# A change to a kernel

A Trainium2 kernel in Tile. Each change is traced through the code before it is run; then its result is given, and at the end why.

## The reference

~~~python
import math
import jax, jax.numpy as jnp
from jax import lax
import numpy as np
D_MODEL = 1024
BATCH = 1
SEQ = 256
DEPTH = 2
N_META = 16
N_MIXERS = 2
POOL_WINDOWS = (2, 4, 8, 16)
N_POOL_GROUPS = len(POOL_WINDOWS)
POOL_GROUP = D_MODEL // N_POOL_GROUPS
DIFF_HEAD_DIM = 64
DIFF_HEADS = D_MODEL // (2 * DIFF_HEAD_DIM)
D_FF = 256 * ((8 * D_MODEL // 3 + 255) // 256)
Q_BLOCK = 128
EPS = 1e-6
N_POOL_LAYERS = (DEPTH + 1) // 2
N_ATTN_LAYERS = DEPTH // 2
kernel_name = 'hybrid_pool_diffattn_macaron'
def rmsnorm(x, g):
    xf = x.astype(jnp.float32)
    y = xf * lax.rsqrt(jnp.mean(xf * xf, axis=-1, keepdims=True) + EPS)
    return (y * g.astype(jnp.float32)).astype(x.dtype)
def swiglu(h, w1, w3, w2):
    return (jax.nn.silu(h @ w1) * (h @ w3)) @ w2
def lambda_init_fn(layer_idx):
    return 0.8 - 0.6 * math.exp(-0.3 * layer_idx)
def causal_multiscale_pool(h, w, b, scale):
    bsz, L, D = h.shape
    hf = h.astype(jnp.float32)
    cs = jnp.pad(jnp.cumsum(hf, axis=1), ((0, 0), (1, 0), (0, 0)))
    hg = hf.reshape(bsz, L, N_POOL_GROUPS, POOL_GROUP)
    csg = cs.reshape(bsz, L + 1, N_POOL_GROUPS, POOL_GROUP)
    t = jnp.arange(L)
    pooled = []
    for g, win in enumerate(POOL_WINDOWS):
        lo = jnp.maximum(t + 1 - win, 0)
        cnt = (t + 1 - lo).astype(jnp.float32)
        pooled.append((csg[:, 1:, g] - csg[:, lo, g]) / cnt[None, :, None])
    pooled = jnp.stack(pooled, axis=2)
    diff = (pooled - hg).astype(h.dtype)
    y = jnp.einsum('blgc,gcd->blgd', diff, w) + b
    return y.reshape(bsz, L, D) * scale
def diff_attention(h, w_qkv, w_o, lq1, lk1, lq2, lk2, subln_g, lambda_init):
    bsz, L, D = h.shape
    H, d = DIFF_HEADS, DIFF_HEAD_DIM
    q, k, v = jnp.split(h @ w_qkv, 3, axis=-1)
    q = q.reshape(bsz, L, H, 2, d)
    k = k.reshape(bsz, L, H, 2, d)
    v = v.reshape(bsz, L, H, 2 * d)
    lam = (jnp.exp(jnp.sum(lq1.astype(jnp.float32) * lk1.astype(jnp.float32)))
           - jnp.exp(jnp.sum(lq2.astype(jnp.float32) * lk2.astype(jnp.float32)))
           + lambda_init)
    n_blk = -(-L // Q_BLOCK)
    Lp = n_blk * Q_BLOCK
    qb = jnp.pad(q, ((0, 0), (0, Lp - L), (0, 0), (0, 0), (0, 0)))
    qb = qb.reshape(bsz, n_blk, Q_BLOCK, H, 2, d).transpose(1, 0, 2, 3, 4, 5)
    key_pos = jnp.arange(L)
    neg = jnp.finfo(jnp.float32).min
    def block(args):
        qi, i = args
        s = jnp.einsum('bqhcd,bkhcd->bhcqk', qi, k).astype(jnp.float32) * (d ** -0.5)
        qpos = i * Q_BLOCK + jnp.arange(Q_BLOCK)
        mask = key_pos[None, :] <= qpos[:, None]
        p = jax.nn.softmax(jnp.where(mask, s, neg), axis=-1)
        a = p[:, :, 0] - lam * p[:, :, 1]
        return jnp.einsum('bhqk,bkhe->bqhe', a.astype(v.dtype), v)
    o = lax.map(block, (qb, jnp.arange(n_blk)))
    o = o.transpose(1, 0, 2, 3, 4).reshape(bsz, Lp, H, 2 * d)[:, :L]
    o = rmsnorm(o, subln_g) * (1.0 - lambda_init)
    return o.reshape(bsz, L, H * 2 * d) @ w_o
def setup_inputs(seed: int = 0) -> dict:
    key = jax.random.key(seed)
    ks = jax.random.split(key, 20)
    f32 = jnp.float32
    nrm = lambda k, s, sc: jax.random.normal(k, s, f32) * sc
    gain = lambda k, s: 1.0 + 0.02 * jax.random.normal(k, s, f32)
    NP, NA = N_POOL_LAYERS, N_ATTN_LAYERS
    return {
        'x': jax.random.normal(ks[0], (BATCH, SEQ, D_MODEL), f32),
        'meta_tokens': nrm(ks[1], (N_META, D_MODEL), 1.0),
        'ffn_norm_pre': gain(ks[2], (DEPTH, 2, D_MODEL)),
        'ffn_norm_post': gain(ks[3], (DEPTH, 2, D_MODEL)),
        'ffn_w1': nrm(ks[4], (DEPTH, 2, D_MODEL, D_FF), D_MODEL ** -0.5),
        'ffn_w3': nrm(ks[5], (DEPTH, 2, D_MODEL, D_FF), D_MODEL ** -0.5),
        'ffn_w2': nrm(ks[6], (DEPTH, 2, D_FF, D_MODEL), D_FF ** -0.5),
        'mix_norm_pre': gain(ks[7], (DEPTH, D_MODEL)),
        'mix_norm_post': gain(ks[8], (DEPTH, D_MODEL)),
        'pool_w': nrm(ks[9], (NP, N_POOL_GROUPS, POOL_GROUP, POOL_GROUP), POOL_GROUP ** -0.5),
        'pool_b': nrm(ks[10], (NP, N_POOL_GROUPS, POOL_GROUP), 0.01),
        'pool_scale': 1.0 + 0.1 * jax.random.normal(ks[11], (NP, D_MODEL), f32),
        'attn_w_qkv': nrm(ks[12], (NA, D_MODEL, 3 * D_MODEL), D_MODEL ** -0.5),
        'attn_w_o': nrm(ks[13], (NA, D_MODEL, D_MODEL), D_MODEL ** -0.5),
        'attn_lambda_q1': nrm(ks[14], (NA, DIFF_HEAD_DIM), 0.1),
        'attn_lambda_k1': nrm(ks[15], (NA, DIFF_HEAD_DIM), 0.1),
        'attn_lambda_q2': nrm(ks[16], (NA, DIFF_HEAD_DIM), 0.1),
        'attn_lambda_k2': nrm(ks[17], (NA, DIFF_HEAD_DIM), 0.1),
        'attn_subln': gain(ks[18], (NA, 2 * DIFF_HEAD_DIM)),
    }
def reference(x, meta_tokens, ffn_norm_pre, ffn_norm_post, ffn_w1, ffn_w3, ffn_w2,
              mix_norm_pre, mix_norm_post, pool_w, pool_b, pool_scale,
              attn_w_qkv, attn_w_o, attn_lambda_q1, attn_lambda_k1, attn_lambda_q2,
              attn_lambda_k2, attn_subln):
    bsz = x.shape[0]
    meta = jnp.broadcast_to(meta_tokens[None].astype(x.dtype), (bsz, N_META, x.shape[-1]))
    h = jnp.concatenate([meta, x], axis=1)
    for i in range(DEPTH):
        f = swiglu(rmsnorm(h, ffn_norm_pre[i, 0]), ffn_w1[i, 0], ffn_w3[i, 0], ffn_w2[i, 0])
        h = h + 0.5 * rmsnorm(f, ffn_norm_post[i, 0])
        hn = rmsnorm(h, mix_norm_pre[i])
        j = i // N_MIXERS
        if i % N_MIXERS == 0:
            m = causal_multiscale_pool(hn, pool_w[j], pool_b[j], pool_scale[j])
        else:
            m = diff_attention(hn, attn_w_qkv[j], attn_w_o[j], attn_lambda_q1[j],
                               attn_lambda_k1[j], attn_lambda_q2[j], attn_lambda_k2[j],
                               attn_subln[j], lambda_init_fn(i))
        h = h + rmsnorm(m, mix_norm_post[i])
        f = swiglu(rmsnorm(h, ffn_norm_pre[i, 1]), ffn_w1[i, 1], ffn_w3[i, 1], ffn_w2[i, 1])
        h = h + 0.5 * rmsnorm(f, ffn_norm_post[i, 1])
    return h[:, N_META:]
_drawn_inputs = setup_inputs
def setup_inputs(seed=0):
    import zlib
    import numpy as np
    out = dict(_drawn_inputs(seed))
    spreads = {}
    factors = {'ffn_norm_post': 3.119,
     'attn_lambda_q1': 200.0,
     'attn_subln': 200.0,
     'mix_norm_pre': 3.01,
     'mix_norm_post': 3.499}
    for name, (base, spread) in spreads.items():
        noise = np.random.default_rng([zlib.crc32(name.encode()), seed]).standard_normal(out[name].shape)
        drawn = base * np.exp(spread * noise) if base else spread * noise
        out[name] = __import__('jax').numpy.asarray(drawn.astype(out[name].dtype))
    for name, factor in factors.items():
        out[name] = (out[name] * factor).astype(out[name].dtype)
    return out
~~~

## The kernel

This version passes the check below. Parts that the changes do not touch are left out, as marked.

~~~python
import math
from contextlib import ExitStack
import concourse.bass as bass
import concourse.tile as tile
from concourse import mybir
from concourse._compat import with_exitstack
from concourse.masks import make_identity
F32 = mybir.dt.float32
F32R = mybir.dt.float32r
AF = mybir.ActivationFunctionType
ALU = mybir.AluOpType
ENG = mybir.EngineType
PSUM = bass.MemoryType.PSUM
P = 128
D = 1024
NK = D // P
NMETA = 16
SEQ = 256
L = NMETA + SEQ
FF = 2816
NB = FF // P
H = 8
HD = 64
EPS = 1e-6
WINDOWS = (2, 4, 8, 16)
NEG = -3.0e38
LAMBDA_INIT = 0.8 - 0.6 * math.exp(-0.3)
UNIT = 1024
W2_CUT = (8, 7, 7)
RAW_BUFS = 6
WT_BUFS = 8
SLACK = 1
EARLY = 3
AHEAD = 1
WARM = 3
ROT = 0
REFILL_POOL = (6, 7)
REFILL = [[0, 0, 0, 0, 1, 1, 2, 2]] * 5
C_FPRE, C_FPOST, C_MPRE, C_MPOST, C_PB, C_PS, C_SUB = 0, 32, 64, 80, 96, 104, 112
C_ALL = 113
class Weights:
    def __init__(self, nc, raw_pool, pool, units):
        self.nc, self.raw_pool, self.pool, self.units = nc, raw_pool, pool, units
        self.raws, self.parts = {}, {}
        self.loaded = self.highs = self.done = self.used = 0
    def _load(self):
        u = self.loaded
        src, n = self.units[u][:2]
        self.raws[u] = self.raw_pool.tile([P, UNIT], F32, tag="raw", name="raw")
        self.nc.sync.dma_start(out=self.raws[u][:, :n], in_=src)
        self.loaded += 1
    def load_ahead(self, upto=10 ** 9):
        while self.loaded < min(len(self.units), self.done + RAW_BUFS, upto):
            self._load()
    def _high(self):
        u = self.highs
        if u == len(self.units):
            return
        self.load_ahead()
        n = self.units[u][1]
        self.highs += 1
        if len(self.units[u]) > 2:
            self.nc.scalar.copy(out=self.units[u][2], in_=self.raws[u][:, :n])
            return
        hi = self.pool.tile([P, UNIT], F32R, tag="whi", name="whi", bufs=WT_BUFS + 1)
        self.nc.scalar.copy(out=hi[:, :n], in_=self.raws[u][:, :n])
        self.parts[u] = [hi, None]
    def split(self, count=1):
        for _ in range(count):
# ... lines 70 to 78 left out
            lo = self.pool.tile([P, UNIT], F32R, tag="wlo", name="wlo")
# ... lines 80 to 83 left out
    def take(self):
        while len(self.units[self.used]) > 2:
            self.used += 1
        u = self.used
        while self.done <= u:
            self.split()
        self.used += 1
        return self.parts.pop(u)
    def refill(self, limit=1, held=0):
        self.split(max(0, min(limit, self.used - held + WT_BUFS - SLACK - self.done)))
@with_exitstack
def trunk(ctx, tc, ht, w13a, w13b, w2t, w2n, wqkva, wqkv, wo, wp, vec, lamv, mask, band, fix, gpost, out):
    nc = tc.nc
    ctx.enter_context(tc.manual_schedule(engines={ENG.PE, ENG.Activation, ENG.DVE, ENG.SP}))
    const = ctx.enter_context(tc.tile_pool(name="const", bufs=1))
    act = ctx.enter_context(tc.tile_pool(name="act", bufs=1))
    raw_pool = ctx.enter_context(tc.tile_pool(name="raw", bufs=RAW_BUFS))
    wt = ctx.enter_context(tc.tile_pool(name="wt", bufs=WT_BUFS))
    tmp = ctx.enter_context(tc.tile_pool(name="tmp", bufs=2))
    units = []
    early = ExitStack()
    bands = early.enter_context(tc.tile_pool(name="bands", bufs=1, side="right")).tile([P, 4, 672], F32R, name="bands")
    def up_units(i, b):
        return [(w13b[i, b - 3, c], 1024) for c in range(2)]
    def ffn_units(i):
        units.extend((w13a[i, k], 768) for k in range(NK))
        for b in range(3, NB):
            units.extend(up_units(i, b))
            if i == 0 and b % 4 == 0 and b < 20:
                units.append((band[:, b // 4 - 1], 672, bands[:, b // 4 - 1]))
        for j in range(NK):
            at = 0
            for m in W2_CUT:
                units.append((w2t[i, j, :, at * P:(at + m) * P], m * P))
                at += m
# ... lines 119 to 131 left out
    h = [act.tile([P, L], F32, name=f"h{j}", tag=f"h{j}") for j in range(NK)]
    vt = const.tile([P, C_ALL], F32, name="vt")
# ... lines 134 to 137 left out
    ones = const.tile([P, P], F32, name="ones")
    nc.gpsimd.memset(ones, -0.5 / D)
    ones_e = const.tile([P, P], F32, name="ones_e")
    nc.gpsimd.memset(ones_e, -0.5 / P)
    eps_c = const.tile([P, 1], F32, name="eps_c")
    nc.gpsimd.memset(eps_c, EPS)
    zero_c = const.tile([P, 1], F32, name="zero_c")
    nc.gpsimd.memset(zero_c, 0.0)
    ident = const.tile([P, P], F32, name="ident")
    make_identity(nc, ident)
    dummy = const.tile([P, 1], F32, name="dummy")
    nc.scalar.activation(out=dummy, in_=eps_c, func=AF.Abs_reciprocal_sqrt)
    half = const.tile([P, 32], F32, name="half")
    pbs = const.tile([P, NK], F32, name="pbs")
    psg = const.tile([P, NK], F32, name="psg")
    subg = const.tile([P, 1], F32, name="subg")
    pbg = const.tile([P, NK], F32, name="pbg")
    fix_t = const.tile([P, 4, NMETA], F32, name="fix_t")
    nc.gpsimd.dma_start(out=fix_t, in_=fix)
    def mm3(out_ap, a, b, start, stop):
        nc.tensor.matmul(out_ap, lhsT=a[0], rhs=b[0], start=start, stop=False)
        nc.tensor.matmul(out_ap, lhsT=a[1], rhs=b[0], start=False, stop=False)
        nc.tensor.matmul(out_ap, lhsT=a[0], rhs=b[1], start=False, stop=stop)
    def wcol(parts, c, n=P):
        return parts[0][:, c:c + n], parts[1][:, c:c + n]
    def xcol(x, lo, hi):
        return x[0][:, lo:hi], x[1][:, lo:hi]
    def warm(bank, operand, count, n=256):
        idle = bank()
        for _ in range(count):
            nc.tensor.matmul(idle[:, :n], lhsT=operand[:, 0:P], rhs=operand[:, 0:n], start=True, stop=True)
    def newton(out, y, s, n, off):
        t = tmp.tile([P, L], F32, tag="nt", name="nt", bufs=1)[:, :n]
        nc.vector.tensor_tensor(t, y, y, ALU.mult)
        nc.vector.scalar_tensor_tensor(t, s, off, t, ALU.add, ALU.mult)
        nc.vector.scalar_tensor_tensor(out, t, 1.5, y, ALU.add, ALU.mult)
    def rsqrt_table(s, n, eps, tag, width=L):
        y = tmp.tile([P, width], F32, tag=f"ny{tag}", name="ny", bufs=1)[:, :n]
        nc.scalar.activation(out=y, in_=s, func=AF.Abs_reciprocal_sqrt, scale=-2.0, bias=eps_c if eps else zero_c)
        return y
    def rsqrt(s, n, eps, tag, width=L, ahead=None):
        y = rsqrt_table(s, n, eps, tag, width)
        if ahead is not None:
            table(ahead, y[:, 0:1])
        newton(y, y, s, n, -0.5 * EPS if eps else 0.0)
        return y
    def table(func, src):
        nc.scalar.activation(out=dummy, in_=src, func=func)
    class Residual:
        def __init__(self, post, gcol):
            self.post, self.g = post, gcol
            self.n = post.n if post else L
            self.sq = [None] * NK
            self.x = [None] * NK
            self.hi = [None] * NK
        def begin(self):
            n = self.n
            for j, (a, b) in enumerate(self.post.ab):
                t = tmp.tile([P, L], F32, tag="rt", name="rt")
                nc.vector.tensor_tensor(t[:, :n], b[:, :n], self.post.y, ALU.mult)
                self.hi[j] = act.tile([P, L], F32R, tag=f"xhi{j}", name="xhi")
                nc.vector.tensor_tensor(self.hi[j][:, :n], a[:, :n], t[:, :n], ALU.add)
            self.post.refine()
            self.product(0)
        def product(self, j):
            n = self.n
            t = tmp.tile([P, L], F32, tag="rt", name="rt")
            nc.vector.tensor_tensor(t[:, :n], self.post.bt[j][:, :n], self.post.r[:, :n], ALU.mult)
            self.t = t
        def tile(self, j):
            n, g = self.n, vt[:, self.g + j:self.g + j + 1]
            hj = h[j][:, :n]
            nc.vector.tensor_tensor(hj, hj, self.t[:, :n], ALU.add)
            hi = self.hi[j]
            if hi is None:
                hi = act.tile([P, L], F32R, tag=f"xhi{j}", name="xhi")
                nc.scalar.mul(out=hi[:, :n], in_=hj, mul=g)
            sq = tmp.tile([P, L], F32, tag="rsq", name="rsq", bufs=3)
            nc.scalar.activation(out=sq[:, :n], in_=hj, func=AF.Square)
            self.sq[j] = sq
            if j < NK - 1:
                self.product(j + 1)
            if j:
                self.square(j - 1)
            lo = act.tile([P, L], F32R, tag=f"xlo{j}", name="xlo")
            nc.vector.scalar_tensor_tensor(lo[:, :n], hj, g, hi[:, :n].bitcast(F32), ALU.mult, ALU.subtract)
            if j == NK - 1:
                self.square(j)
            self.x[j] = (hi, lo)
        def square(self, j):
            n = self.n
            if j == 0:
                return
            acc = tmp.tile([P, L], F32, tag="acc", name="acc")
            prev = self.sq[0] if j == 1 else self.acc
            nc.vector.tensor_tensor(acc[:, :n], prev[:, :n], self.sq[j][:, :n], ALU.add)
            self.acc = acc
    class Start(Residual):
        def begin(self):
            pass
        def tile(self, j):
            hi = act.tile([P, L], F32R, tag=f"xhi{j}", name="xhi")
            lo = act.tile([P, L], F32R, tag=f"xlo{j}", name="xlo")
            g = vt[:, self.g + j:self.g + j + 1]
            nc.scalar.mul(out=hi, in_=h[j], mul=g)
            nc.vector.scalar_tensor_tensor(lo, h[j], g, hi.bitcast(F32), ALU.mult, ALU.subtract)
            sq = tmp.tile([P, L], F32, tag="rsq", name="rsq", bufs=3)
            nc.scalar.activation(out=sq, in_=h[j], func=AF.Square)
            self.sq[j] = sq
            self.x[j] = (hi, lo)
            self.square(j)
    class Post:
        def __init__(self, n, gains, next_gain, ahead=AHEAD):
            self.n, self.gains, self.next, self.ahead, self.acc = n, gains, next_gain, ahead, None
            self.ab = []
            self.bt = [None] * NK
            self.sq = [None] * NK
        def first(self, j):
            if j >= self.ahead:
                return
            n, g = self.n, vt[:, self.next + j:self.next + j + 1]
            a = act.tile([P, L], F32, tag=f"xlo{j}", name="a")
            b = act.tile([P, L], F32, tag=f"xhi{j}", name="b")
            nc.scalar.mul(out=a[:, :n], in_=h[j][:, :n], mul=g)
            nc.scalar.mul(out=b[:, :n], in_=self.bt[j][:, :n], mul=g)
            self.ab.append((a, b))
        def scaled(self, j, y, bias=None):
            self.bt[j] = act.tile([P, L], F32, tag=f"bt{j}", name="bt")
            o, g = self.bt[j][:, :self.n], self.gains[:, j:j + 1]
            if bias is None:
                nc.scalar.mul(out=o, in_=y, mul=g)
            else:
                nc.scalar.activation(out=o, in_=y, func=AF.Identity, scale=g, bias=bias)
        def squared(self, j, y, scale=1.0, bias=0.0, add=True):
            n = self.n
            sq = tmp.tile([P, L], F32, tag="sq", name="sq", bufs=3)
            nc.scalar.activation(out=sq[:, :n], in_=y, func=AF.Square, scale=scale, bias=bias)
            self.sq[j] = sq
            if add and j < NK - 1:
                self.add(j)
        def add(self, j):
            n, sq = self.n, self.sq[j]
            if self.acc is None:
                self.acc = sq
            else:
                acc = tmp.tile([P, L], F32, tag="pacc", name="pacc")
                nc.vector.tensor_tensor(acc[:, :n], self.acc[:, :n], sq[:, :n], ALU.add)
                self.acc = acc
        def rms(self, bank, eps):
            n = self.n
            s = bank()
            nc.tensor.matmul(s[:, :n], lhsT=ones, rhs=self.acc[:, :n], start=True, stop=False)
            nc.tensor.matmul(s[:, :n], lhsT=ones, rhs=self.sq[NK - 1][:, :n], start=False, stop=True)
            self.s, self.off = s[:, :n], -0.5 * EPS if eps else 0.0
            self.y = rsqrt_table(self.s, n, eps, "r1")
        def refine(self):
            self.r = tmp.tile([P, L], F32, tag="r1", name="r1", bufs=1)
            newton(self.r[:, :self.n], self.y, self.s, self.n, self.off)
    def first_blocks(res, us, spans, sums, refill):
        parts = {}
        def go(k, pairs, start=False, stop=False):
            for a, x in pairs:
                for q, n in enumerate(spans):
                    nc.tensor.matmul(us[q][:, :n], lhsT=parts[k][a][:, q * P:(q + 1) * P], rhs=x[:, :n],
                                     start=start, stop=stop)
                start = False
        res.begin()
        ahead = sum(x is not None for x in res.hi)
        for k in range(ahead):
            parts[k] = w.take()
            go(k, [(0, res.hi[k]), (1, res.hi[k])], start=k == 0)
        for k in range(NK):
            res.tile(k)
            hi, lo = res.x[k]
            if k >= ahead:
                parts[k] = w.take()
                go(k, [(0, hi)], start=k == 0)
                if k == NK - 1:
                    sums()
                go(k, [(1, hi)])
            go(k, [(0, lo)], stop=k == NK - 1)
            w.refill(refill[k])
    class Gate:
        def __init__(self, n, r2, pool, per_block):
            self.n, self.r2, self.pool, self.per_block = n, r2, pool, per_block
            self.parts = {}
        def scale(self, u1):
            a = tmp.tile([P, L], F32, tag="ua", name="ua", bufs=3)
            nc.vector.tensor_tensor(a[:, :self.n], u1[:, :self.n], self.r2[:, :self.n], ALU.mult)
            return a
        def silu(self, a):
            self.s = a
            nc.scalar.activation(out=a[:, :self.n], in_=a[:, :self.n], func=AF.Silu)
            return a
        def product(self, b, s, u3):
            n, name = self.n, f"{b}" if self.per_block else ""
            bufs = 1 if self.per_block else 5
            nc.vector.tensor_tensor(s[:, :n], u3[:, :n], s[:, :n], ALU.mult)
            hi = self.pool.tile([P, n], F32R, tag="ghi" + name, name="ghi", bufs=bufs)
            lo = self.pool.tile([P, n], F32R, tag="glo" + name, name="glo", bufs=bufs)
            nc.scalar.copy(out=hi, in_=s[:, :n])
            self.parts[b] = (hi, lo)
            self.left = (lo, s, hi)
        def low(self):
            lo, s, hi = self.left
            nc.vector.tensor_tensor(lo, s[:, :self.n], hi.bitcast(F32), ALU.subtract)
        def group(self, us):
            ss = [self.silu(self.scale(us[2 * b])) for b in range(3)]
            left = []
            for b in range(3):
                self.product(b, ss[b], us[2 * b + 1])
                left.append(self.left)
            w.refill(1)
            for self.left in left:
                self.low()
            w.refill(1)
    def ffn(i, res, ps, post):
        n = L
        def bank():
            return ps.tile([P, 512], F32, tag="bank", name="bank")
        with tc.tile_pool(name=f"ffn{i}", bufs=1, reuse_waits="tile") as gp:
            us = [bank() for _ in range(6)]
            s2 = bank()
            first_blocks(res, us, [n] * 6,
                         lambda: nc.tensor.matmul(s2[:, :n], lhsT=ones, rhs=res.acc, start=True, stop=True), REFILL[i])
            r2 = rsqrt(s2[:, :n], n, True, "r2", ahead=AF.Silu)
            post.acc = tmp.tile([P, L], F32, tag="pacc", name="pacc")
            nc.vector.tensor_scalar(post.acc, s2[:, :n], -0.5 * EPS, -2.0 * EPS * D / P, ALU.add, ALU.mult)
            gate = Gate(n, r2, gp, True)
            gate.group(us)
            for b in range(3, NB):
                u1, u3 = bank(), bank()
                for c, u in enumerate((u1, u3)):
                    parts = w.take()
                    for k in range(NK):
                        mm3(u[:, :n], wcol(parts, k * P), res.x[k], k == 0, k == NK - 1)
                    if c == 0:
                        s = gate.silu(gate.scale(u1))
                        w.refill(2)
                    else:
                        gate.product(b, s, u3)
                        w.refill(1)
                        gate.low()
            table(AF.Abs_reciprocal_sqrt, gate.s[:, 0:1])
            for j in range(NK):
                y = bank()
                b = 0
                for q, m in enumerate(W2_CUT):
                    parts = w.take()
                    for o in range(m):
                        mm3(y[:, :n], wcol(parts, o * P), gate.parts[b], b == 0, b == NB - 1)
                        b += 1
                    if j < NK - 1 or q == 0:
                        w.refill(2)
                post.squared(j, y[:, :n])
                if j < NK - 1:
                    post.scaled(j, y[:, :n])
                    post.first(j)
            post.rms(bank, False)
            post.scaled(NK - 1, y[:, :n])
    def pool_mix(res, ps, post):
        def bank():
            return ps.tile([P, 512], F32, tag="bank", name="bank")
        tok = ((0, P), (P, 2 * P), (2 * P, L))
        rows = (P, P, NMETA)
        z = [[bank() for _ in rows] for _ in range(2)]
        sums = bank()[:, 0:3]
        idle = bank()
        nc.vector.memset(sums, 0.0)
        res.begin()
        def inner(g, kc):
            for ti, m in enumerate(rows):
                x = xcol(res.x[2 * g + kc], *tok[ti])
                mm3(z[g // 2][ti][:m, (g % 2) * 256:(g % 2 + 1) * 256], x,
                    wcol(parts, ((g % 2) * 2 + kc) * 256, 256), kc == 0, kc == 1)
        for j in range(NK):
            res.tile(j)
            if j % 4 == 0:
                parts = w.take()
            inner(j // 2, 0) if j % 2 == 0 else None
            if j == NK - 1:
                for ti, m in enumerate(rows):
                    nc.tensor.matmul(sums[:m, ti:ti + 1], lhsT=res.acc[:, tok[ti][0]:tok[ti][1]], rhs=ones[:, 0:1],
                                     start=True, stop=True)
            inner(j // 2, 1) if j % 2 else None
            warm(lambda: idle, parts[0], WARM)
        r2 = rsqrt(sums, 3, True, "rc", 3)
        warm(lambda: idle, parts[0], 24)
        with tc.tile_pool(name="poolw", bufs=1, reuse_waits="tile") as pw:
            zs = []
            for q in range(2):
                row = []
                for ti, m in enumerate(rows):
                    zhi = pw.tile([P, 512], F32R, tag=f"zhi{q}{ti}", name="zhi")
                    zlo = pw.tile([P, 512], F32R, tag=f"zlo{q}{ti}", name="zlo")
# ... lines 433 to 463 left out
    def attention(res, ap, mask_t, nlam, lam, bank_of):
        lam_t, lp, ls = lam
        def bank():
            return bank_of[0]()
        o_parts = [None] * H
        st = {}
        def evac_q(hh, q):
            qf = ap.tile([P, SEQ], F32, tag="qf", name="qf", bufs=3)
            nc.vector.tensor_tensor(qf, q[:, :SEQ], st["r2"][:, :SEQ], ALU.mult)
            st[hh] = {"q": qf}
        def evac_k(hh, k):
            kf = ap.tile([P, L], F32, tag="kf", name="kf", bufs=3)
            nc.vector.tensor_tensor(kf[:, NMETA:], k[:, :SEQ], st["r2"][:, :SEQ], ALU.mult)
            nc.vector.tensor_tensor(kf[:, :NMETA], k[:, SEQ:L], st["r2"][:, SEQ:L], ALU.mult)
            st[hh]["k"] = kf
        def evac_v(hh, v):
            vf = ap.tile([P, L], F32, tag="vf", name="vf", bufs=3)
            nc.scalar.copy(out=vf, in_=v[:, :L])
            st[hh]["v"] = vf
        def scores(hh):
            qf, kf = st[hh]["q"], st[hh]["k"]
            out_s = []
            for c in range(2):
                rows = slice(c * HD, (c + 1) * HD)
                b = bank()
                nc.tensor.matmul(b[:, 0:144], lhsT=qf[rows, :P], rhs=kf[rows, :144], start=True, stop=True)
                nc.tensor.matmul(b[:, 144:144 + L], lhsT=qf[rows, P:], rhs=kf[rows, :], start=True, stop=True)
                out_s.append(b)
            return out_s
        def vtrans(hh):
            vf = st[hh]["v"]
            b = bank()
            nc.tensor.transpose(b[:, 0:P], vf[:, 0:P], ident)
            nc.tensor.transpose(b[:, P:2 * P], vf[:, P:2 * P], ident)
            nc.tensor.transpose(b[:16, 2 * P:3 * P], vf[:, 2 * P:L], ident)
            vh = ap.tile([P, 3 * P], F32, tag="vh", name="vh", bufs=3)
            rc = st["rc"]
            for c, m in ((0, P), (1, P), (2, 16)):
                nc.scalar.mul(out=vh[:m, c * P:(c + 1) * P], in_=b[:m, c * P:(c + 1) * P], mul=rc[:m, c:c + 1])
            st[hh]["vh"] = vh
        def softmax_max(hh, sb):
            mx = ap.tile([P, 4], F32, tag="mx", name="mx")
            es = []
            for c in range(2):
                for i, (s, m, n) in enumerate(((sb[c][:, 0:144], mask_t[:, 128:L], 144), (sb[c][:, 144:144 + L], mask_t, L))):
                    t = ap.tile([P, n], F32, tag=f"sc{c}{i}", name="sc")
                    nc.vector.tensor_tensor_reduce(out=t, in0=s, in1=m, scale=1.0, scalar=NEG, op0=ALU.add, op1=ALU.max,
                                                   accum_out=mx[:, 2 * c + i:2 * c + i + 1])
                    es.append(t)
            nc.vector.tensor_scalar(mx, mx, -(HD ** -0.5), None, ALU.mult)
            st[hh]["es"] = (es, mx)
        def softmax_exp(hh):
            es, mx = st[hh]["es"]
            sm = ap.tile([P, 4], F32, tag="sm", name="sm")
            for q in range(4):
                nc.scalar.activation(out=es[q], in_=es[q], func=AF.Exp, scale=HD ** -0.5, bias=mx[:, q:q + 1],
                                     accum_out=sm[:, q:q + 1])
            st[hh]["sm"] = sm
        def softmax_mix(hh):
            es, sm = st[hh]["es"][0], st[hh]["sm"]
            nc.vector.reciprocal(sm, sm)
            at = []
            for i in range(2):
                nc.vector.tensor_scalar(es[2 + i], es[2 + i], sm[:, 2 + i:3 + i], nlam, ALU.mult, ALU.mult)
            for i, n in ((0, 144), (1, L)):
                a = ap.tile([P, n], F32, tag=f"a{i}", name="a", bufs=3)
                nc.vector.scalar_tensor_tensor(a, es[i], sm[:, i:i + 1], es[2 + i], ALU.mult, ALU.add)
                at.append(a)
            st[hh]["a"] = at
        def atrans(hh):
            a0, a1 = st[hh]["a"]
            b1, b2 = bank(), bank()
            nc.tensor.transpose(b1[:, 0:P], a0[:, 16:144], ident)
            nc.tensor.transpose(b1[:, P:2 * P], a1[:, 16:144], ident)
            nc.tensor.transpose(b1[:, 2 * P:3 * P], a1[:, 144:272], ident)
            nc.tensor.transpose(b2[:16, 0:P], a0[:, 0:16], ident)
            nc.tensor.transpose(b2[:16, P:2 * P], a1[:, 0:16], ident)
            at = ap.tile([P, 3 * P], F32, tag="at", name="at")
            am = ap.tile([16, 2 * P], F32, tag="am", name="am")
            nc.scalar.copy(out=at, in_=b1[:, 0:3 * P])
            nc.scalar.copy(out=am, in_=b2[:16, 0:2 * P])
            st[hh]["at"] = (at, am)
        def mix(hh):
            vh = st[hh]["vh"]
            at, am = st[hh]["at"]
            o = bank()
            nc.tensor.matmul(o[:, 0:256], lhsT=vh[:, 0:P], rhs=at[:, 0:256], start=True, stop=False)
            nc.tensor.matmul(o[:, P:256], lhsT=vh[:, P:2 * P], rhs=at[:, 256:384], start=False, stop=False)
            nc.tensor.matmul(o[:, 0:256], lhsT=vh[:16, 2 * P:3 * P], rhs=am, start=False, stop=True)
            sq = ap.tile([P, SEQ], F32, tag="osq", name="osq")
            nc.scalar.activation(out=sq, in_=o[:, :SEQ], func=AF.Square)
            st[hh]["o"] = (o, sq)
        def norm(hh):
            n = SEQ
            o, sq = st[hh]["o"]
            s = bank()
            nc.tensor.matmul(s[:, :n], lhsT=ones_e, rhs=sq, start=True, stop=True)
            y = ap.tile([P, SEQ], F32, tag="oy", name="oy")
            nc.scalar.activation(out=y, in_=s[:, :n], func=AF.Ln, scale=-2.0, bias=eps_c)
            nc.scalar.activation(out=y, in_=y, func=AF.Exp, scale=-0.5)
            st[hh]["n"] = (s, y)
        def scale_o(hh):
            n = SEQ
            o = st[hh]["o"][0]
            s, y = st[hh]["n"]
            newton(y, y, s[:, :n], n, -0.5 * EPS)
            of = ap.tile([P, SEQ], F32, tag="of", name="of")
            nc.vector.scalar_tensor_tensor(of, o[:, :SEQ], subg, y, ALU.mult, ALU.mult)
            hi = ap.tile([P, SEQ], F32R, tag=f"ohi{hh}", name="ohi", bufs=1)
            lo = ap.tile([P, SEQ], F32R, tag=f"olo{hh}", name="olo", bufs=1)
            nc.scalar.copy(out=hi, in_=of)
            nc.vector.tensor_tensor(lo, of, hi.bitcast(F32), ALU.subtract)
            o_parts[hh] = (hi, lo)
        us = [bank() for _ in range(6)]
        spans = [SEQ, L, L] * 2
        s2 = bank()
        nc.vector.memset(s2[:, 300:303], 0.0)
        def sums():
            nc.tensor.matmul(s2[:, :L], lhsT=ones, rhs=res.acc, start=True, stop=True)
            for ti, m in enumerate((P, P, NMETA)):
                nc.tensor.matmul(s2[:m, 300 + ti:301 + ti], lhsT=res.acc[:, ti * P:ti * P + m], rhs=ones[:, 0:1],
                                 start=True, stop=True)
        first_blocks(res, us, spans, sums, REFILL[3])
        st["r2"] = rsqrt(s2[:, :L], L, True, "r2")
        st["rc"] = rsqrt(s2[:, 300:303], 3, True, "rc", 3)
        nc.scalar.preload_act_table_set("natural_log_exp_and_others")
        nc.vector.tensor_tensor(lp, lam_t[:, 0::2, :], lam_t[:, 1::2, :], ALU.mult)
        nc.vector.tensor_reduce(ls, lp, mybir.AxisListType.X, ALU.add)
        nc.scalar.activation(out=ls, in_=ls, func=AF.Exp)
        nc.vector.tensor_tensor(nlam, ls[:, 1:2], ls[:, 0:1], ALU.subtract)
        nc.vector.tensor_scalar(nlam, nlam, -LAMBDA_INIT, None, ALU.add)
        for hh in range(2):
            evac_q(hh, us[3 * hh])
            evac_k(hh, us[3 * hh + 1])
            evac_v(hh, us[3 * hh + 2])
        def project(c):
            n = SEQ if c == 0 else L
            b = bank()
            parts = w.take()
            for k in range(NK):
                mm3(b[:, :n], wcol(parts, k * P), xcol(res.x[k], 0, n), k == 0, k == NK - 1)
            return b
        evac_q(2, project(0))
        w.refill(1)
        evac_k(2, project(1))
        sb = scores(0)
# ... lines 610 to 616 left out
        softmax_exp(1)
        w.refill(1)
        softmax_mix(0)
        sb = scores(2)
        vtrans(2)
        softmax_max(2, sb)
        w.refill(2)
        softmax_exp(2)
        softmax_mix(1)
        mixed = {3: (0,), 4: (1,), 5: (2, 3), 6: (4,), 7: (5,)}
        ready = ()
        for hh in range(3, H):
# ... lines 629 to 631 left out
            evac_q(hh, q)
            w.refill(1)
            softmax_mix(hh - 1)
            evac_k(hh, project(1))
            if hh == H - 1:
                for _ in range(ROT):
                    bank()
            ready = mixed[hh]
            for m in ready:
                atrans(m)
            w.refill(2)
            evac_v(hh, project(2))
            for m in ready:
# ... lines 645 to 655 left out
    def attn_out(o_parts, steps, pu, py, post, bank_of):
        atrans, mix, norm, scale_o = steps
        bank_of[0] = lambda: pu.tile([P, 512], F32, tag="u", name="u")
        n = SEQ
        ys, parts = [], []
        for j in range(4):
            ys.append(py.tile([P, 512], F32, tag="y", name="y"))
            parts.append(w.take())
        def heads(j, lo, hi):
            for hh in range(lo, hi):
                mm3(ys[j][:, :n], wcol(parts[j], hh * P), o_parts[hh], hh == 0, hh == H - 1)
        atrans(6)
# ... lines 668 to 678 left out
        for lo in (5, 6):
            for j in range(4):
                heads(j, lo, lo + 1)
        w.refill(2, held=4)
        for j in range(NK):
            if j >= 4:
                ys.append(py.tile([P, 512], F32, tag="y", name="y"))
# ... lines 686 to 689 left out
            if j < NK - 1:
                post.scaled(j, ys[j][:, :n])
                post.first(j)
                w.refill(1, held=max(0, 3 - j))
            if j == 5:
                table(AF.Abs_reciprocal_sqrt, post.bt[5][:, 0:1])
        post.rms(bank_of[0], True)
        post.scaled(NK - 1, ys[NK - 1][:, :n])
    def last_ffn(res, fp, pu, py):
        n = SEQ
        def ubank():
            return pu.tile([P, 512], F32, tag="u", name="u")
        def ybank():
            return py.tile([P, 512], F32, tag="y", name="y")
        gp = fp.tile([P, D], F32, name="gp")
        nc.sync.dma_start(out=gp, in_=gpost)
        us = [ubank() for _ in range(4)] + [ybank() for _ in range(2)]
        s2 = ybank()
        def sums():
            nc.tensor.matmul(s2[:, :n], lhsT=ones, rhs=res.acc[:, :n], start=True, stop=True)
            for t in range(2):
                nc.tensor.matmul(s2[:, 300 + t:301 + t], lhsT=res.acc[:, t * P:(t + 1) * P], rhs=ones[:, 0:1],
                                 start=True, stop=True)
        first_blocks(res, us, [n] * 6, sums, REFILL[4])
        r2 = rsqrt(s2[:, :n], n, True, "r2", ahead=AF.Silu)
        epsb = fp.tile([P, 2], F32, name="epsb")
        nc.vector.tensor_scalar(epsb, s2[:, 300:302], -0.5 * EPS, -2.0 * EPS, ALU.add, ALU.mult)
        gate = Gate(n, r2, fp, False)
        gate.group(us)
        gs = gate.parts
        hn = [fp.tile([P, D], F32, name=f"hn{t}", tag=f"hn{t}") for t in range(2)]
        def down(b):
            parts = w.take()
            g = gs.pop(b)
            for t in range(2):
                for d in range(2):
                    mm3(ys[t][d], xcol(g, t * P, (t + 1) * P), wcol(parts, d * 512, 512), b == 0, b == NB - 1)
        for b in range(3, NB):
            u1, u3 = ybank() if b == 3 else ubank(), ubank()
            for c, u in enumerate((u1, u3)):
                parts = w.take()
                for k in range(NK):
                    mm3(u[:, :n], wcol(parts, k * P), xcol(res.x[k], 0, n), k == 0, k == NK - 1)
                if c == 0:
                    s = gate.silu(gate.scale(u1))
                    w.refill(2)
                else:
                    gate.product(b, s, u3)
                    w.refill(1)
                    gate.low()
            if b == 3:
# ... lines 741 to 750 left out
        last = [(w.take(), gs.pop(b)) for b in range(NB - 3, NB)]
        for t in range(2):
            ms = fp.tile([P, 2], F32, tag="ms", name="ms", bufs=2)
            yg = fp.tile([P, D], F32, tag="yg", name="yg", bufs=2)
            junk = fp.tile([P, 512], F32, tag="junk", name="junk", bufs=2)
            o = fp.tile([P, D], F32, tag="o", name="o", bufs=2)
            for d in range(2):
                y = ys[t][d]
                for q, (parts, g) in enumerate(last):
                    mm3(y, xcol(g, t * P, (t + 1) * P), wcol(parts, d * 512, 512), False, q == 2)
                nc.scalar.activation(out=junk, in_=y, func=AF.Square, scale=1.0 / 32.0, accum_out=ms[:, d:d + 1])
                if d == 0:
                    part = fp.tile([P, 1], F32, tag="part", name="part", bufs=2)
                    nc.vector.tensor_tensor(part, ms[:, 0:1], epsb[:, t:t + 1], ALU.add)
                else:
                    v = fp.tile([P, 1], F32, tag="v", name="v", bufs=2)
                    r = fp.tile([P, 1], F32, tag="r", name="r", bufs=2)
                    q = fp.tile([P, 1], F32, tag="q", name="q", bufs=2)
                    nc.scalar.activation(out=r, in_=ms[:, 1:2], func=AF.Abs_reciprocal_sqrt, bias=part)
                    nc.vector.tensor_scalar(v, ms[:, 1:2], part, -0.5, ALU.add, ALU.mult)
                c = slice(d * 512, (d + 1) * 512)
                nc.vector.scalar_tensor_tensor(yg[:, c], y, 0.5, gp[:, c], ALU.mult, ALU.mult)
            nc.vector.scalar_tensor_tensor(q, r, r, v, ALU.mult, ALU.mult)
            nc.vector.scalar_tensor_tensor(r, q, 1.5, r, ALU.add, ALU.mult)
            for q, (c0, c1) in enumerate(((0, 512), (512, 768), (768, 1024))):
                nc.vector.scalar_tensor_tensor(o[:, c0:c1], yg[:, c0:c1], r, hn[t][:, c0:c1], ALU.mult, ALU.add)
                (nc.scalar if t and q == 1 else nc.sync).dma_start(out=out[t, :, c0:c1], in_=o[:, c0:c1])
    nc.vector.tensor_scalar(half, vt[:, C_FPOST:C_FPOST + 32], 0.5, None, ALU.mult)
    mp0, mp1 = C_MPOST, C_MPOST + NK
    with tc.tile_pool(name="ps", bufs=8, space=PSUM) as ps:
        warm(lambda: ps.tile([P, 512], F32, tag="bank", name="bank"), ones, 11, P)
        post = Post(L, half[:, 0:8], C_MPRE, 0)
        ffn(0, Start(None, C_FPRE), ps, post)
        nc.vector.tensor_tensor(pbs, vt[:, C_PB:C_PB + NK], vt[:, C_PS:C_PS + NK], ALU.mult)
        nc.vector.tensor_tensor(psg, vt[:, C_PS:C_PS + NK], vt[:, mp0:mp1], ALU.mult)
        nc.vector.tensor_tensor(pbg, pbs, vt[:, mp0:mp1], ALU.mult)
        nc.vector.tensor_scalar(subg, vt[:, C_SUB:C_SUB + 1], 1.0 - LAMBDA_INIT, None, ALU.mult)
        res = Residual(post, C_MPRE)
        post = Post(L, psg, C_FPRE + 8)
        pool_mix(res, ps, post)
        early.close()
        res = Residual(post, C_FPRE + 8)
        post = Post(L, half[:, 8:16], C_FPRE + 16)
        ffn(1, res, ps, post)
        res = Residual(post, C_FPRE + 16)
        post = Post(L, half[:, 16:24], C_MPRE + 8)
        ffn(2, res, ps, post)
        res = Residual(post, C_MPRE + 8)
        post = Post(SEQ, vt[:, mp1:mp1 + NK], C_FPRE + 24)
        late = ExitStack()
        ap = late.enter_context(tc.tile_pool(name="attn", bufs=2, reuse_waits="tile"))
        mask_t = ap.tile([P, L], F32, name="mask_t", bufs=1)
        nc.sync.dma_start(out=mask_t, in_=mask)
        lam_t = ap.tile([P, 4, HD], F32, name="lam_t", bufs=1)
        nc.sync.dma_start(out=lam_t, in_=lamv)
        lp = ap.tile([P, 2, HD], F32, name="lp", bufs=1)
        ls = ap.tile([P, 2], F32, name="ls", bufs=1)
        nlam = ap.tile([P, 1], F32, name="nlam", bufs=1)
        bank_of = [lambda: ps.tile([P, 512], F32, tag="bank", name="bank")]
        o_parts, steps = attention(res, ap, mask_t, nlam, (lam_t, lp, ls), bank_of)
    with tc.tile_pool(name="pu", bufs=4, space=PSUM, reuse_waits="tile") as pu, \
            tc.tile_pool(name="py", bufs=4, space=PSUM, reuse_waits="tile") as py:
        attn_out(o_parts, steps, pu, py, post, bank_of)
        late.close()
        with tc.tile_pool(name="ffn3", bufs=1, reuse_waits="tile") as fp:
            last_ffn(Residual(post, C_FPRE + 24), fp, pu, py)
def _layout(x, meta_tokens, ffn_norm_pre, ffn_norm_post, ffn_w1, ffn_w3, ffn_w2, mix_norm_pre, mix_norm_post,
            pool_w, pool_b, pool_scale, attn_w_qkv, attn_w_o, attn_lambda_q1, attn_lambda_k1, attn_lambda_q2,
# ... lines 819 to 821 left out
    def cols(a):
        return np.asarray(a).reshape(-1, P).T
# ... lines 824 to 857 left out
def kernel(**inputs):
# ... lines 859 to 865 left out
    for name, a in laid.items():
        arrays[f"in_{name}"] = a
        args.append(nc.dram_tensor(f"in_{name}", a.shape, mybir.dt.from_np(a.dtype), kind="ExternalInput").ap())
    args.append(nc.dram_tensor("out_0", (2, P, D), F32, kind="ExternalOutput").ap())
# ... lines 870 to 875 left out
~~~

## The check

Each version is built for the chip and then run in the instruction-level simulator with its race detector on. The run must end, and the outputs must be finite and agree with the reference within bounds. A version can fail by a data race, a semaphore race, a deadlock, NaN or inf, wrong values, a read of memory that it has not written, or a refusal by the build. The simulator fills memory that was never written with NaN and refuses most reads of bytes that still belong to an earlier tile. Tile gives a tile its slot at its first write; tiles of one tag take their slots in the order in which the code first writes them, while other ready work may be reordered; a deadlock over slots is found when the kernel is built.

## Change 1, to the kernel above

~~~diff
--- before.py
+++ after.py
@@ -31,9 +31,9 @@
 WT_BUFS = 8
 SLACK = 1
 EARLY = 3
-AHEAD = 1
+AHEAD = (0, 1, 1, 1, 1)
+ORDER = [(0, 1, 2, 3, 4, 5, 6, 7)] * 5
 WARM = 3
-ROT = 0
 REFILL_POOL = (6, 7)
 REFILL = [[0, 0, 0, 0, 1, 1, 2, 2]] * 5
 C_FPRE, C_FPOST, C_MPRE, C_MPOST, C_PB, C_PS, C_SUB = 0, 32, 64, 80, 96, 104, 112
@@ -186,8 +186,9 @@
     class Residual:
         def __init__(self, post, gcol):
             self.post, self.g = post, gcol
+            self.t = self.sq = None
             self.n = post.n if post else L
-            self.sq = [None] * NK
+            self.acc = None
             self.x = [None] * NK
             self.hi = [None] * NK
         def begin(self):
@@ -198,13 +199,14 @@
                 self.hi[j] = act.tile([P, L], F32R, tag=f"xhi{j}", name="xhi")
                 nc.vector.tensor_tensor(self.hi[j][:, :n], a[:, :n], t[:, :n], ALU.add)
             self.post.refine()
-            self.product(0)
         def product(self, j):
             n = self.n
             t = tmp.tile([P, L], F32, tag="rt", name="rt")
             nc.vector.tensor_tensor(t[:, :n], self.post.bt[j][:, :n], self.post.r[:, :n], ALU.mult)
             self.t = t
-        def tile(self, j):
+        def tile(self, j, after=None):
+            if self.t is None:
+                self.product(j)
             n, g = self.n, vt[:, self.g + j:self.g + j + 1]
             hj = h[j][:, :n]
             nc.vector.tensor_tensor(hj, hj, self.t[:, :n], ALU.add)
@@ -214,28 +216,28 @@
                 nc.scalar.mul(out=hi[:, :n], in_=hj, mul=g)
             sq = tmp.tile([P, L], F32, tag="rsq", name="rsq", bufs=3)
             nc.scalar.activation(out=sq[:, :n], in_=hj, func=AF.Square)
-            self.sq[j] = sq
-            if j < NK - 1:
-                self.product(j + 1)
-            if j:
-                self.square(j - 1)
+            self.t = None
+            if after is not None:
+                self.product(after)
+                self.flush()
+            self.sq = sq
             lo = act.tile([P, L], F32R, tag=f"xlo{j}", name="xlo")
             nc.vector.scalar_tensor_tensor(lo[:, :n], hj, g, hi[:, :n].bitcast(F32), ALU.mult, ALU.subtract)
-            if j == NK - 1:
-                self.square(j)
+            if after is None:
+                self.flush()
             self.x[j] = (hi, lo)
-        def square(self, j):
-            n = self.n
-            if j == 0:
+        def flush(self):
+            n, sq, self.sq = self.n, self.sq, None
+            if self.acc is None or sq is None:
+                self.acc = sq
                 return
             acc = tmp.tile([P, L], F32, tag="acc", name="acc")
-            prev = self.sq[0] if j == 1 else self.acc
-            nc.vector.tensor_tensor(acc[:, :n], prev[:, :n], self.sq[j][:, :n], ALU.add)
+            nc.vector.tensor_tensor(acc[:, :n], self.acc[:, :n], sq[:, :n], ALU.add)
             self.acc = acc
     class Start(Residual):
         def begin(self):
             pass
-        def tile(self, j):
+        def tile(self, j, after=None):
             hi = act.tile([P, L], F32R, tag=f"xhi{j}", name="xhi")
             lo = act.tile([P, L], F32R, tag=f"xlo{j}", name="xlo")
             g = vt[:, self.g + j:self.g + j + 1]
@@ -243,11 +245,11 @@
             nc.vector.scalar_tensor_tensor(lo, h[j], g, hi.bitcast(F32), ALU.mult, ALU.subtract)
             sq = tmp.tile([P, L], F32, tag="rsq", name="rsq", bufs=3)
             nc.scalar.activation(out=sq, in_=h[j], func=AF.Square)
-            self.sq[j] = sq
+            self.sq = sq
             self.x[j] = (hi, lo)
-            self.square(j)
+            self.flush()
     class Post:
-        def __init__(self, n, gains, next_gain, ahead=AHEAD):
+        def __init__(self, n, gains, next_gain, ahead):
             self.n, self.gains, self.next, self.ahead, self.acc = n, gains, next_gain, ahead, None
             self.ab = []
             self.bt = [None] * NK
@@ -293,7 +295,7 @@
         def refine(self):
             self.r = tmp.tile([P, L], F32, tag="r1", name="r1", bufs=1)
             newton(self.r[:, :self.n], self.y, self.s, self.n, self.off)
-    def first_blocks(res, us, spans, sums, refill):
+    def first_blocks(res, us, spans, sums, refill, order):
         parts = {}
         def go(k, pairs, start=False, stop=False):
             for a, x in pairs:
@@ -306,17 +308,20 @@
         for k in range(ahead):
             parts[k] = w.take()
             go(k, [(0, res.hi[k]), (1, res.hi[k])], start=k == 0)
-        for k in range(NK):
-            res.tile(k)
+        for i, k in enumerate(order):
+            last = i == NK - 1
+            res.tile(k, None if last else order[i + 1])
             hi, lo = res.x[k]
             if k >= ahead:
                 parts[k] = w.take()
                 go(k, [(0, hi)], start=k == 0)
-                if k == NK - 1:
+                if last:
                     sums()
                 go(k, [(1, hi)])
-            go(k, [(0, lo)], stop=k == NK - 1)
-            w.refill(refill[k])
+            elif last:
+                sums()
+            go(k, [(0, lo)], stop=last)
+            w.refill(refill[i])
     class Gate:
         def __init__(self, n, r2, pool, per_block):
             self.n, self.r2, self.pool, self.per_block = n, r2, pool, per_block
@@ -359,7 +364,7 @@
             us = [bank() for _ in range(6)]
             s2 = bank()
             first_blocks(res, us, [n] * 6,
-                         lambda: nc.tensor.matmul(s2[:, :n], lhsT=ones, rhs=res.acc, start=True, stop=True), REFILL[i])
+                         lambda: nc.tensor.matmul(s2[:, :n], lhsT=ones, rhs=res.acc, start=True, stop=True), REFILL[i], ORDER[i])
             r2 = rsqrt(s2[:, :n], n, True, "r2", ahead=AF.Silu)
             post.acc = tmp.tile([P, L], F32, tag="pacc", name="pacc")
             nc.vector.tensor_scalar(post.acc, s2[:, :n], -0.5 * EPS, -2.0 * EPS * D / P, ALU.add, ALU.mult)
@@ -411,7 +416,7 @@
                 mm3(z[g // 2][ti][:m, (g % 2) * 256:(g % 2 + 1) * 256], x,
                     wcol(parts, ((g % 2) * 2 + kc) * 256, 256), kc == 0, kc == 1)
         for j in range(NK):
-            res.tile(j)
+            res.tile(j, j + 1 if j < NK - 1 else None)
             if j % 4 == 0:
                 parts = w.take()
             inner(j // 2, 0) if j % 2 == 0 else None
@@ -583,7 +588,7 @@
             for ti, m in enumerate((P, P, NMETA)):
                 nc.tensor.matmul(s2[:m, 300 + ti:301 + ti], lhsT=res.acc[:, ti * P:ti * P + m], rhs=ones[:, 0:1],
                                  start=True, stop=True)
-        first_blocks(res, us, spans, sums, REFILL[3])
+        first_blocks(res, us, spans, sums, REFILL[3], ORDER[3])
         st["r2"] = rsqrt(s2[:, :L], L, True, "r2")
         st["rc"] = rsqrt(s2[:, 300:303], 3, True, "rc", 3)
         nc.scalar.preload_act_table_set("natural_log_exp_and_others")
@@ -633,9 +638,6 @@
             w.refill(1)
             softmax_mix(hh - 1)
             evac_k(hh, project(1))
-            if hh == H - 1:
-                for _ in range(ROT):
-                    bank()
             ready = mixed[hh]
             for m in ready:
                 atrans(m)
@@ -710,7 +712,7 @@
             for t in range(2):
                 nc.tensor.matmul(s2[:, 300 + t:301 + t], lhsT=res.acc[:, t * P:(t + 1) * P], rhs=ones[:, 0:1],
                                  start=True, stop=True)
-        first_blocks(res, us, [n] * 6, sums, REFILL[4])
+        first_blocks(res, us, [n] * 6, sums, REFILL[4], ORDER[4])
         r2 = rsqrt(s2[:, :n], n, True, "r2", ahead=AF.Silu)
         epsb = fp.tile([P, 2], F32, name="epsb")
         nc.vector.tensor_scalar(epsb, s2[:, 300:302], -0.5 * EPS, -2.0 * EPS, ALU.add, ALU.mult)
@@ -779,24 +781,24 @@
     mp0, mp1 = C_MPOST, C_MPOST + NK
     with tc.tile_pool(name="ps", bufs=8, space=PSUM) as ps:
         warm(lambda: ps.tile([P, 512], F32, tag="bank", name="bank"), ones, 11, P)
-        post = Post(L, half[:, 0:8], C_MPRE, 0)
+        post = Post(L, half[:, 0:8], C_MPRE, AHEAD[0])
         ffn(0, Start(None, C_FPRE), ps, post)
         nc.vector.tensor_tensor(pbs, vt[:, C_PB:C_PB + NK], vt[:, C_PS:C_PS + NK], ALU.mult)
         nc.vector.tensor_tensor(psg, vt[:, C_PS:C_PS + NK], vt[:, mp0:mp1], ALU.mult)
         nc.vector.tensor_tensor(pbg, pbs, vt[:, mp0:mp1], ALU.mult)
         nc.vector.tensor_scalar(subg, vt[:, C_SUB:C_SUB + 1], 1.0 - LAMBDA_INIT, None, ALU.mult)
         res = Residual(post, C_MPRE)
-        post = Post(L, psg, C_FPRE + 8)
+        post = Post(L, psg, C_FPRE + 8, AHEAD[1])
         pool_mix(res, ps, post)
         early.close()
         res = Residual(post, C_FPRE + 8)
-        post = Post(L, half[:, 8:16], C_FPRE + 16)
+        post = Post(L, half[:, 8:16], C_FPRE + 16, AHEAD[2])
         ffn(1, res, ps, post)
         res = Residual(post, C_FPRE + 16)
-        post = Post(L, half[:, 16:24], C_MPRE + 8)
+        post = Post(L, half[:, 16:24], C_MPRE + 8, AHEAD[3])
         ffn(2, res, ps, post)
         res = Residual(post, C_MPRE + 8)
-        post = Post(SEQ, vt[:, mp1:mp1 + NK], C_FPRE + 24)
+        post = Post(SEQ, vt[:, mp1:mp1 + NK], C_FPRE + 24, AHEAD[4])
         late = ExitStack()
         ap = late.enter_context(tc.tile_pool(name="attn", bufs=2, reuse_waits="tile"))
         mask_t = ap.tile([P, L], F32, name="mask_t", bufs=1)
~~~

### Trace

1. The diff, hunk by hunk.
   - Constants: `AHEAD` becomes the tuple `(0, 1, 1, 1, 1)`, `ORDER` holds five identity orders, and `ROT` goes.
   - `Residual.__init__`: `self.t` and `self.sq` start as None, and the list `self.sq` becomes a single name. `self.acc` starts as None.
   - `begin`: drops `self.product(0)` (tag `rt`, two slots).
   - `Residual.tile`: gains `after` and calls the product lazily. `square` becomes `flush` (tags `rsq`, `acc`).
   - `Start.tile`: sets `self.sq`, then calls `flush()`.
   - `Post.__init__`: `ahead` loses its default.
   - `first_blocks`: walks `order`, and `elif last: sums()` is new.
   - Callers pass `ORDER[i]`, `ORDER[3]`, `ORDER[4]`. `pool_mix` passes `j + 1` or None. The `ROT` loop is removed. Five `Post(...)` calls pass `AHEAD[0]` to `AHEAD[4]`.

2. Constants and `Post`. Before, the first `Post` had an explicit 0 and the other four defaulted to 1. The tuple gives 0, 1, 1, 1, 1, so `first` does the same work: no `a`/`b` pair for the first `Post`, one pair (j = 0) for each other. All five printed constructors pass the argument. `for _ in range(ROT)` ran zero trips, so its removal takes out no `bank()` call and no wait.

3. Moved `product(0)`. Who writes `self.t` before `nc.vector.tensor_tensor(hj, hj, self.t[:, :n], ALU.add)`? At k = 0, `self.t` is None, so `if self.t is None: self.product(j)` writes a fresh `rt` tile first. It reads `post.bt[0]` and `post.r`. The latter was written by `self.post.refine()` in `begin`, and `bt[0]` by the earlier `scaled`. For k = 1 to 7, `self.product(after)` in the preceding tile has set `self.t` to product 1 to 7, since the orders are identities. Each tile therefore adds its own product.

4. Could the move make a cycle? With `ahead` = 1, `begin` writes one `rt` tile and `hi[0]`. Then `w.take()` and the matmuls of `go(0, ...)` are issued, and only after them product 0. Those matmuls need `res.hi[0]` and the weight parts, neither of which comes from product 0. The `rt` slots: the `begin` tile is one, product 0 the second, and product 1 reuses the first, whose only reader was the add into `hi[0]`. That reader is earlier in VectorE's stream. Part of `split` is left out, but nothing printed there takes `self.t`, so no cycle shows.

5. `first_blocks`. With ahead = 1, k = 0 skips `w.take()` and does the low part. k = 1 to 6 take weights as before. At i = 7, k = 7 >= ahead, so `go(hi)`, `sums()`, `go(1, hi)`, then the low part with stop True. The `elif last` arm needs k < ahead at the last position, which never happens here. `start=k == 0` falls on the first matmul either way: in the ahead loop for ahead = 1, and in the main loop for the first FFN, where `Start` leaves `hi` all None and ahead = 0. `refill[i]` equals `refill[k]`.

6. `Start.tile` by hand. Tile 0: `self.sq = sq0`, `flush()` sees `acc` None and sets `acc = sq0`. Tile 1: `acc = sq0 + sq1`. Tile 7: `acc` = sum of sq0 to sq7. The first FFN's sum is complete.

7. `Residual.tile` by hand. Is every square added once?
   - Tile 0, after = 1: `flush()` takes `self.sq` None and `acc` stays None; then `self.sq = sq0`.
   - Tile 1, after = 2: flush makes `acc = sq0`; then `self.sq = sq1`.
   - Tile 2, after = 3: `acc = sq0 + sq1`; then `self.sq = sq2`. The live `rsq` tiles are sq0, sq1, sq2, three slots of `bufs=3`, and the add frees two before sq3 is written.
   - Tile 6, after = 7: flush adds sq5; then `self.sq = sq6`.
   - Tile 7, after = None: the block `if after is not None:` holds both `self.product(after)` and `self.flush()`, so neither runs. `self.sq = sq` then replaces sq6 with sq7, and the closing `if after is None: self.flush()` adds sq7 only.

   sq6 is never added. The earlier code ran `if j: self.square(j - 1)` outside the `j < NK - 1` test, so at j = 7 it added sq6 and then sq7.

8. Does anything restore sq6? `sums()` multiplies `ones` by `res.acc`, and no printed line reads sq6 afterwards; the list that kept it is gone. The sums in `ffn(1)`, `ffn(2)`, `pool_mix`, `attention` and `last_ffn` all come from this `acc`. Each covers seven of eight 128-channel tiles but still carries the factor `-0.5 / D`.

9. Size. The mean square falls to about 7/8, so the reciprocal root rises by about sqrt(8/7) = 1.069, varying by token. Does the following norm cancel it? A factor per token in front of a linear map followed by a norm mostly would cancel. In the FFNs, however, it enters through `scale(u1)` before `AF.Silu`, which is not homogeneous, so the output's direction changes. In attention both `evac_q` and `evac_k` multiply by `st["r2"]`, so logits grow by about 1.14. With `mix_norm_pre` multiplied by 3.01 the logits have a spread of roughly 9, and a 14 per cent stretch reshapes the softmax. Its values are also weighted per key through `rc`. The later norm removes none of that, and the post gains of 3.1 and 3.5 carry it into `h`.

10. Might the unread sq6 fail otherwise? Its slot is in `rsq`, written by ScalarE; the next tile in that slot is a ScalarE write as well, and Tile orders the slot's reuse. Every byte that `acc` uses was written: `acc` is sq0 from tile 1 on, so there is no None operand at `sums()` and no unwritten read. The sum stays positive, so the reciprocal root is finite. The operands of `flush` are two SBUF fp32 tiles starting at partition 0, legal for VectorE. No pool grows.

11. Weighing. The certain fault is the skipped flush at the last tile of each `Residual`, met on every schedule and first used in `pool_mix`. No order, slot or legality fault was found to come before it. The left-out lines of `pool_mix`, `attn_out` and `last_ffn` could not put sq6 into sums built from this `acc`. The forecast is a run that ends with finite outputs outside the bounds.

Verdict before the run: it gives wrong values (chance of passing: 3 in 100).

### Result

The version gave wrong values.

~~~text
output 0 (1, 256, 1024): relative error 7.093e-02 (under 2e-2 is asked for); farthest at (0, 172, 594): -4.678767204284668 for -1.5463736057281494
~~~

## Trying a fix

Step 7 found this fault. The relative error 7.093e-02 against the 2e-2 limit, with a finite -4.678767204284668 for -1.5463736057281494 at (0, 172, 594), fits step 9's enlarged reciprocal root. The flush must run in every `Residual.tile`; `Start.tile` already does so.

~~~diff
--- before.py
+++ after.py
@@ -220,5 +220,5 @@
             if after is not None:
                 self.product(after)
-                self.flush()
+            self.flush()
             self.sq = sq
             lo = act.tile([P, L], F32R, tag=f"xlo{j}", name="xlo")
~~~

The last tile now flushes sq6 before `self.sq = sq`, then sq7 after the low part, so `acc` holds all eight squares. At tile 0 the flush meets None twice and leaves `acc` None. The seven adds, their order and the use of `rsq` and `acc` slots match the kernel before the change. The remaining risk is a second numerical fault hidden by the first; the lazy `product(0)` and the identity orders show none. Chance of passing: 96 in 100.

The patched version passed the check.

The run confirms that the moved line cures the fault within the check's bounds; it was not run on a chip. Nothing of the change is given up: the lazy product and `order` stay. With identity orders it does not test other orders. There `w.take()` in `first_blocks` may need mending, since for `k >= ahead` it hands out the parts in the fixed order of `units`, which the printed FFN lines build with k rising. `start=k == 0` assumes only that tile 0 comes first, and only where `ahead` is 0.

## Why change 1 failed

The rule comes from the code: `ones` holds `-0.5 / D`, so each of the eight squares must enter `acc` once, and a pending square must be flushed before its single name is overwritten.

A chip would be harmed too, since the failing version never issues the instruction that adds sq6; not run there.

The trace in hindsight. The forecast was right, and step 7 decided it by running tile 7 by hand. Step 9 showed why later norms leave the error visible; its 1.069 and 1.14 recount as the root of 8/7 and 8/7 itself. Its logit spread of "roughly 9" is an estimate that the printed results do not test. Step 9's "The later norm removes none of that" reaches too far: `norm` takes out, up to `EPS`, the part of the `rc` factor that is common to all keys; the part that differs from key to key and the stretch of the logits remain. Step 4 rested in part on the left-out lines of `split`, as it said; the patched version keeps the lazy product and passed. Step 10 is false at "`acc` is sq0 from tile 1 on": `acc` is sq0 only after tile 1's flush, and tile 2 makes it `sq0 + sq1`. Its conclusion, that every byte that `acc` uses was written, still holds.

To carry over. When a delayed accumulation is rewritten so that one pending item is held in a single name, run the last trip by hand and check that the pending item is flushed before the name is overwritten.
